# A change to a kernel

A Trainium2 kernel in Tile. Each change is traced through the code before it is run; then its result is given, and at the end why.

## The inputs

From the reference program:

~~~python
D_MODEL = 1024
BATCH = 1
SEQ = 512
DEPTH = 1
D_MIX = D_MODEL
D_CONV = 512
N_CONV_GROUPS = 8
CONV_WIDTH = 3
N_HEADS = 8
HEAD_DIM = 64
D_ATTN = N_HEADS * HEAD_DIM
D_IN = 3 * D_CONV + 3 * D_ATTN
MOBA_BLOCK = 256
MOBA_TOPK = 3
Q_CHUNK = 64
N_GROUPS = 4
EXPERTS_PER_GROUP = 8
N_EXPERTS = N_GROUPS * EXPERTS_PER_GROUP
TOP_K_INNER = 2
D_EXPERT = 512
DISPATCH_BLOCK = 256
PLE_DIM = 256
LN_EPS = 1e-5
DEEPNORM_ALPHA = (2 * DEPTH) ** 0.25
DEEPNORM_BETA = (8 * DEPTH) ** -0.25
kernel_name = "hymba_conv_moba_hmoe_deepnorm"
_drawn_inputs = setup_inputs
def setup_inputs(seed: int = 0) -> dict:
    key = jax.random.key(seed)
    ks = jax.random.split(key, 20)
    f32 = jnp.float32
    nrm = lambda k, shape, sc: jax.random.normal(k, shape, f32) * sc
    L = DEPTH
    return {
        "x": nrm(ks[0], (BATCH, SEQ, D_MODEL), 1.0),
        "p": nrm(ks[1], (DEPTH, BATCH, SEQ, PLE_DIM), 1.0),
        "w_in": nrm(ks[2], (L, D_MODEL, D_IN), D_MODEL ** -0.5),
        "w_conv": nrm(ks[3], (L, CONV_WIDTH, D_CONV), CONV_WIDTH ** -0.5),
        "w_out": nrm(ks[4], (L, D_MIX, D_MODEL), D_MIX ** -0.5 * DEEPNORM_BETA),
        "ln1_g": 1.0 + nrm(ks[5], (L, D_MODEL), 0.02),
        "ln1_b": nrm(ks[6], (L, D_MODEL), 0.02),
        "w_router_g": nrm(ks[7], (L, D_MODEL, N_GROUPS), D_MODEL ** -0.5),
        "b_router_g": nrm(ks[8], (L, N_GROUPS), 0.01),
        "w_router_e": nrm(ks[9], (L, D_MODEL, N_EXPERTS), D_MODEL ** -0.5),
        "b_router_e": nrm(ks[10], (L, N_EXPERTS), 0.01),
        "w_gate": nrm(ks[11], (L, N_EXPERTS, D_MODEL, D_EXPERT), D_MODEL ** -0.5),
        "w_up": nrm(ks[12], (L, N_EXPERTS, D_MODEL, D_EXPERT), D_MODEL ** -0.5),
        "w_down": nrm(ks[13], (L, N_EXPERTS, D_EXPERT, D_MODEL), D_EXPERT ** -0.5 * DEEPNORM_BETA),
        "w_ple_gate": nrm(ks[14], (L, D_MODEL, D_MODEL), D_MODEL ** -0.5),
        "w_ple_proj": nrm(ks[15], (L, PLE_DIM, D_MODEL), PLE_DIM ** -0.5 * DEEPNORM_BETA),
        "ln2_g": 1.0 + nrm(ks[16], (L, D_MODEL), 0.02),
        "ln2_b": nrm(ks[17], (L, D_MODEL), 0.02),
    }
def setup_inputs(seed=0):
    import zlib
    import numpy as np
    out = dict(_drawn_inputs(seed))
    spreads = {}
    factors = {'b_router_g': 21.743, 'b_router_e': 8.0, 'ln2_g': 8.181, 'ln2_b': 8.22}
    for name, (base, spread) in spreads.items():
        noise = np.random.default_rng([zlib.crc32(name.encode()), seed]).standard_normal(out[name].shape)
        drawn = base * np.exp(spread * noise) if base else spread * noise
        out[name] = __import__('jax').numpy.asarray(drawn.astype(out[name].dtype))
    for name, factor in factors.items():
        out[name] = (out[name] * factor).astype(out[name].dtype)
    return out
~~~

## The kernel

This version passes the check below. Parts that the changes do not touch are left out, as marked.

~~~python
from collections import deque
from contextlib import ExitStack
from functools import partial
import concourse.bass as bass
import concourse.tile as tile
from concourse import mybir
from concourse._compat import with_exitstack
F32 = mybir.dt.float32
F32R = mybir.dt.float32r
BF16 = mybir.dt.bfloat16
I32 = mybir.dt.int32
U32 = mybir.dt.uint32
AF = mybir.ActivationFunctionType
ALU = mybir.AluOpType
AX = mybir.AxisListType
P = 128
T = 512
NT = T // P
D = 1024
KD = D // P
NH = 8
HD = 64
NE = 32
EPG = 8
FE = 512
CAP = 64
NBLK = T // CAP
GE = 4
NG = NE // GE
NP = NE // 2
NR = 8 + NE
ALPHA = 2.0 ** 0.25
EPS = 1e-5
NEG = -1.0e30
SEL = 1024.0
N_SLOTS = 23
WARM = 9
AHEAD, AHEAD_R = {}, 1
PLE_EARLY, PLE = 1, {6: 3, 8: 3, 10: 3, 12: 3, 13: 1, 14: 2}
WEIGHTS = [1.5, 0, 1.5, 0] + [3, 1.5] + [0, 1.5, 0]
C_ID = 0
C_TRI = C_ID + P
C_MASK = C_TRI + P
C_IOTA = C_MASK + P
C_EIOTA = C_IOTA + CAP
C_GIOTA = C_EIOTA + NE
C_SMOD = C_GIOTA + NE
C_KEY = C_SMOD + 1
C_KE = C_KEY + (NBLK - 1) * NE
C_KO = C_KE + (NBLK - 1) * NE
C_END = C_KO + (NBLK - 1) * NE
class Big:
    def __init__(self, s, t):
        self.s, self.t = s, t
def quarter(t, i):
    return t[:, i * 512:(i + 1) * 512]
class Slots:
    def __init__(self, pool, n):
        self.pool, self.q, self.n = pool, deque(range(n)), 0
    def take(self, shape, dtype=F32):
        s = self.q.popleft()
        self.n += 1
        return Big(s, self.pool.tile(list(shape), dtype, tag=f"u{s}", name=f"big{self.n}"))
    def give(self, *bigs):
        for b in bigs:
            self.q.append(b.s)
    def left(self):
        return len(self.q)
@with_exitstack
def hybrid_moe_layer_kernel(ctx: ExitStack, tc: tile.TileContext, xT, xtok, pT, w_in, w_conv, w_out, ln1, w_r,
# ... lines 71 to 73 left out
    cpool = ctx.enter_context(tc.tile_pool(name="cpool", bufs=1))
    upool = ctx.enter_context(tc.tile_pool(name="upool", bufs=1))
    spool = ctx.enter_context(tc.tile_pool(name="spool", bufs=2))
    psum = ctx.enter_context(tc.tile_pool(name="psum", bufs=1, space=bass.MemoryType.PSUM))
    slots = Slots(upool, N_SLOTS)
    banks = {"mm": 2, "s": 3, "y": 2, "z": 1}
    def ps(tag):
        return psum.tile([P, 512], F32, tag=tag, name=f"ps_{tag}", bufs=banks[tag])
    def sm(name, shape, dtype=F32, bufs=2):
        return spool.tile(list(shape), dtype, tag=name, name=name, bufs=bufs)
    def split(hi, lo, raw):
        nc.scalar.copy(hi, raw)
        nc.vector.tensor_sub(lo, raw, hi.bitcast(F32))
    def split_parts(hi, lo, raw, n):
        a = hi.t.shape[1] // n
        for i in range(n):
            c = slice(i * a, (i + 1) * a)
            split(hi.t[:, c], lo.t[:, c], raw.t[:, c])
            if i == n - 1:
                slots.give(raw)
            yield
    def mm3(o, ah, al, bh, bl, first, last):
        nc.tensor.matmul(o, ah, bh, start=first, stop=False)
        nc.tensor.matmul(o, ah, bl, start=False, stop=False)
        nc.tensor.matmul(o, al, bh, start=False, stop=last)
# ... lines 99 to 101 left out
    def pump(reserve, ahead=99):
        while queue and slots.left() > reserve and len(loaded) < ahead and queue[0][0] not in closed:
            key, src, shape = queue.popleft()
            b = slots.take(shape)
            if callable(src):
                src(b.t)
            else:
                nc.sync.dma_start(b.t, src)
            loaded[key] = b
    wants, got = deque(), {}
    def claim(key, shape, dtype=F32, urgent=False):
        (wants.appendleft if urgent else wants.append)((key, shape, dtype))
    def serve(all_=True):
        while wants and slots.left():
            key, shape, dtype = wants.popleft()
            got[key] = slots.take(shape, dtype)
        if all_ and not wants:
            pump(0)
    def grab(key):
        if key not in got:
            serve(False)
        return got.pop(key)
    def need(key):
        while key not in loaded:
            pump(slots.left() - 1)
        return loaded.pop(key)
    cs = cpool.tile([P, C_END], F32, name="cs")
    wconv = cpool.tile([P, 4, 3], F32, name="wconv")
    wr = cpool.tile([P, KD, NR], F32, name="wr")
    br = cpool.tile([1, NR], F32, name="br")
    one1 = cpool.tile([1, P], F32, name="one1")
    ident = cs[:, C_ID:C_ID + P]
    iota = cs[:, C_IOTA:C_IOTA + CAP]
    eiota = cs[:, C_EIOTA:C_EIOTA + NE]
    giota = cs[:, C_GIOTA:C_GIOTA + NE]
    smod = cs[:, C_SMOD:C_SMOD + 1]
    identb = cpool.tile([P, P], BF16, name="identb")
    trib = cpool.tile([P, P], BF16, name="trib")
    maskb = cpool.tile([P, P], BF16, name="maskb")
    onesb = cpool.tile([P, P], BF16, name="onesb")
    lnc = cpool.tile([P, 4], F32, name="lnc")
    zerob = cpool.tile([P, P], BF16, name="zerob")
    nc.gpsimd.memset(onesb, 1.0)
    nc.gpsimd.memset(zerob, 0.0)
    nc.gpsimd.memset(one1, 1.0)
    nc.gpsimd.memset(lnc[:, 0:1], EPS)
    nc.gpsimd.memset(lnc[:, 3:4], EPS * D)
    nc.gpsimd.memset(lnc[:, 1:2], -0.5)
    nc.gpsimd.memset(lnc[:, 2:3], -1.0)
    warm = ps("z")
    for _ in range(WARM):
        nc.tensor.matmul(warm, zerob, onesb[:, 0:1].to_broadcast([P, 512]), start=True, stop=True)
# ... lines 154 to 157 left out
    for k, e in first:
        nc.sync.dma_start(xr[k // 4].t[:, k % 4:k % 4 + e - k], xT[:, k:e])
        nc.sync.dma_start(w0.t[:, k:e], w_in[order[0]][:, k:e])
    for c in order[1:]:
        queue.append((("w", c), w_in[c], [P, KD, 256]))
    pump(0, 2)
    nc.sync.dma_start(cs, cst)
    nc.sync.dma_start(wconv, w_conv)
    nc.sync.dma_start(wr, w_r)
    nc.sync.dma_start(br, b_r)
    for j in (2, 3):
        queue.append((("wo", j), w_out[j], [P, 2, D]))
    for j in range(2):
        queue.append((("x", j), xtok[j], [P, 2, D]))
    for j in (0, 1):
        queue.append((("wo", j), w_out[j], [P, 2, D]))
    queue.append((("ln1",), ln1.broadcast_to([P, 2 * D]), [P, 2 * D]))
    def load_half(n, h, q, t):
        for i in range(2):
            nc.sync.dma_start(t[:, i].rearrange("p (a n) -> p a n", a=2),
                              w_e[n, 8 + 2 * q + i][:, :, h * 512:(h + 1) * 512])
    def proj_part(t, c):
        return t[:, 1024 + (c % 2) * 512:1536 + (c % 2) * 512].rearrange("p (k n) -> p k n", k=2)
    def load_proj(t, c):
        nc.sync.dma_start(proj_part(t, c), w_pp[:, :, c * 256:(c + 1) * 256])
    def load_pq(t):
        nc.sync.dma_start(t[:, 0:2 * T].rearrange("p (k n) -> p k n", k=2), pT)
        load_proj(t, 0)
        load_proj(t, 1)
    tasks = {}
    for n in sorted(PLE):
        t = PLE_EARLY + sum(len(v) for v in tasks.values())
        tasks[n] = list(range(t, t + PLE[n]))
# ... lines 191 to 207 left out
    for k, e in first:
        a, b = k // 4, slice(k % 4, k % 4 + e - k)
        split(xh[a].t[:, b], xl[a].t[:, b], xr[a].t[:, b])
        split(wh.t[:, k:e], wl.t[:, k:e], w0.t[:, k:e])
    slots.give(*xr, w0)
    nc.gpsimd.tensor_copy(identb, ident)
    nc.gpsimd.tensor_copy(trib, cs[:, C_TRI:C_TRI + P])
    nc.gpsimd.tensor_copy(maskb, cs[:, C_MASK:C_MASK + P])
    heads = {}
    vt = slots.take([P, NT, FE])
    yah = slots.take([P, 4, T], F32R)
    yal = slots.take([P, 4, T], F32R)
    att = {}
    ybank = {}
    def head_tiles(half):
        u = [slots.take([P, 4 * T], F32R) for _ in range(3)]
        for h in range(4):
            heads[4 * half + h] = [quarter(u[i].t, h) for i in range(3)]
        heads[("u", half)] = u
    def put_q(hp, o):
        for h in range(2):
            r, z = slice(64 * h, 64 * h + 64), slice(64 - 64 * h, 128 - 64 * h)
            q = heads[2 * hp + h][0]
            nc.scalar.activation(q[r], o[r], AF.Copy, scale=HD ** -0.5)
            nc.vector.scalar_tensor_tensor(q[z], o[r], HD ** -0.5, q[r].bitcast(F32), op0=ALU.mult, op1=ALU.subtract)
    def put_k(hp, o):
        for h in range(2):
            r, z = slice(64 * h, 64 * h + 64), slice(64 - 64 * h, 128 - 64 * h)
            _, kh, kl = heads[2 * hp + h]
            nc.scalar.copy(kh[r], o[r])
            nc.scalar.copy(kh[z], o[r])
            nc.vector.tensor_sub(kl[r], o[r], kh[r].bitcast(F32))
            nc.vector.tensor_sub(kl[z], o[r], kh[r].bitcast(F32))
    def att_bufs(n):
        return [quarter(att[n].t, 2 * (n % 2) + h) for h in range(2)]
# ... lines 243 to 262 left out
    def att_turn(n):
        i = n % 4
        for h, p in enumerate(att_bufs(n)):
            t = ps("y")
            for j in range(i + 1):
                nc.tensor.transpose(t[:, j * P:(j + 1) * P], p[:, j * P:(j + 1) * P], ident)
            (nc.scalar.copy if h else nc.vector.tensor_copy)(p[:, 0:(i + 1) * P], t[:, 0:(i + 1) * P])
    def att_values(n):
        hp, i = divmod(n, 4)
        pts = att_bufs(n)
# ... lines 273 to 288 left out
    def att_step(limit):
        a, b, c = pos
        if a < limit:
            att_scores(a)
            pos[0] += 1
        if b < a - 1 or a == limit and b < a:
            att_turn(b)
            pos[1] += 1
        if c < b:
            att_values(c)
            pos[2] += 1
# ... lines 300 to 318 left out
    def load_wo(j):
        raw = need(("wo", j))
        woh[j], wol[j] = slots.take([P, 2, D], F32R), slots.take([P, 2, D], F32R)
        return split_parts(woh[j], wol[j], raw, 2)
    parts = deque()
    def step_pieces(i):
        for _ in range((2, 1, 1, 2)[i]):
            piece()
    def ready_chunk(ci):
        raw = need(("w", order[ci]))
        h, l = slots.take([P, KD, 256], F32R), slots.take([P, KD, 256], F32R)
        ready[ci] = (h, l)
        return split_parts(h, l, raw, 4)
    def piece():
        while parts:
            try:
                return next(parts[0])
            except StopIteration:
                parts.popleft()
# ... lines 338 to 402 left out
    def project(tt, half, yh, yl, js):
        o = ps("mm")
        ts, cs_ = slice(tt * P, (tt + 1) * P), slice(half * 512, (half + 1) * 512)
        for k in range(4):
            j, r = js[k // 2], k % 2
            mm3(o, yh.t[:, k, ts], yl.t[:, k, ts], woh[j].t[:, r, cs_], wol[j].t[:, r, cs_], k == 0, k == 3)
        return o
    xres = [need(("x", j)) for j in range(2)]
    def row(tt, half=None):
        t = xres[tt // 2].t[:, tt % 2]
        return t if half is None else t[:, half * 512:(half + 1) * 512]
    for tt in range(NT):
# ... lines 415 to 422 left out
    def norm(t, st, g, b):
        mv, rs = sm("mv", [P, 2]), sm("rs", [P, 1])
        nc.vector.bn_aggr(mv, st)
        nc.gpsimd.tensor_tensor(rs, mv[:, 1:2], lnc[:, 0:1], op=ALU.add)
        nc.gpsimd.tensor_tensor(rs, rs, lnc[:, 1:2], op=ALU.pow)
        nc.vector.scalar_tensor_tensor(t, t, mv[:, 0:1], g, op0=ALU.subtract, op1=ALU.mult)
        nc.vector.scalar_tensor_tensor(t, t, rs, b, op0=ALU.mult, op1=ALU.add)
# ... lines 430 to 433 left out
    rm = cpool.tile([P, NT, NE], F32, name="rm")
    rmb = cpool.tile([P, NT, NE], BF16, name="rmb")
    mb = cpool.tile([P, NT, NE], BF16, name="mb")
    wtok = cpool.tile([P, NT, NE], F32, name="wtok")
    def mix_row(tt):
        st = sm("st", [P, 2, 6])
        for half in range(2):
            o = project(tt, half, ych, ycl, (0, 1))
            r = row(tt, half)
            nc.vector.tensor_add(r, r, o)
            nc.vector.bn_stats(st[:, half], r)
        norm(row(tt), st, ln1t.t[:, 0:D], ln1t.t[:, D:2 * D])
    def turn_row(tt):
        t = row(tt)
        for q in range(2):
            o = ps("y")
            for k in range(4):
                c = 4 * q + k
                nc.tensor.transpose(o[:, k * P:(k + 1) * P], t[:, c * P:(c + 1) * P], ident)
            (nc.vector.tensor_copy if tt == NT - 1 and q else nc.scalar.copy)(
                x1T[tt // 2].t[:, 4 * q:4 * q + 4, (tt % 2) * P:(tt % 2 + 1) * P], o.rearrange("p (k n) -> p k n", k=4))
        h, l = x1h[tt // 2].t[:, tt % 2], x1l[tt // 2].t[:, tt % 2]
        nc.scalar.copy(h, t)
        nc.gpsimd.tensor_sub(l, t, h.bitcast(F32))
        if tt % 2:
            slots.give(xres[tt // 2])
    def logits(tt):
        o = ps("s")
        hs = [slice(i * CAP, (i + 1) * CAP) for i in range(2)]
        for h in hs:
            nc.tensor.matmul(o[h, 0:NR], one1[:, h], br, start=True, stop=False)
        for k in range(KD):
            for i, h in enumerate(hs):
                c = (tt % 2) * P + i * CAP
                nc.tensor.matmul(o[h, 0:NR], x1T[tt // 2].t[:, k, c:c + CAP], wr[:, k], start=False, stop=(k == KD - 1))
        return o
    wsp = cpool.tile([P, NT, NE, 2], F32R, name="wsp")
    lgs = cpool.tile([P, NT, 4], F32, name="lgs")
    gtop = cpool.tile([P, NT, 8], F32, name="gtop")
    etop = cpool.tile([P, NT, 8], F32, name="etop")
    jf = cpool.tile([P, NT, 2], F32, name="jf")
    m1 = cpool.tile([P, NT, NE], F32, name="m1")
    def route(tt, o):
        i8, gf, le, j8 = sm("i8", [P, 8], U32), sm("gf", [P, 1]), sm("le", [P, NE]), sm("j8", [P, 8], U32)
        nc.vector.max(gtop[:, tt], o[:, 0:8])
        nc.vector.max_index(i8, gtop[:, tt], o[:, 0:8])
        nc.vector.tensor_copy(gf, i8[:, 0:1])
        nc.vector.tensor_scalar(le, giota, gf, NEG, op0=ALU.not_equal, op1=ALU.mult)
        nc.vector.tensor_add(le, le, o[:, 8:NR])
        nc.vector.max(etop[:, tt], le)
        nc.vector.max_index(j8, etop[:, tt], le)
        nc.vector.tensor_copy(jf[:, tt], j8[:, 0:2])
        nc.vector.tensor_scalar(m1[:, tt], eiota, jf[:, tt, 0:1], None, op0=ALU.is_equal)
        nc.vector.scalar_tensor_tensor(mb[:, tt], eiota, jf[:, tt, 1:2], m1[:, tt], op0=ALU.is_equal, op1=ALU.add)
        nc.vector.tensor_copy(lgs[:, tt], o[:, 0:4])
    def token_weights():
# ... lines 490 to 494 left out
        yield
        w2 = sm("w2", [P, 2, NT], bufs=1)
        nc.vector.tensor_reduce(sg, eg, axis=AX.X, op=ALU.add)
        nc.vector.scalar_tensor_tensor(sg, dl, 1.0, sg, op0=ALU.add, op1=ALU.mult)
        nc.vector.reciprocal(w2[:, 0], sg)
        nc.vector.tensor_mul(w2[:, 1], w2[:, 0], dl)
        nc.vector.tensor_sub(wtok, mb, m1)
        nc.vector.tensor_mul(wtok, wtok, w2[:, 1, :, None].to_broadcast([P, NT, NE]))
        nc.vector.tensor_mul(m1, m1, w2[:, 0, :, None].to_broadcast([P, NT, NE]))
        nc.vector.tensor_add(wtok, wtok, m1)
        nc.vector.tensor_copy(wsp[:, :, :, 0], wtok)
        nc.vector.tensor_sub(wsp[:, :, :, 1], wtok, wsp[:, :, :, 0].bitcast(F32))
        yield
    def rank(tt):
        r = ps("s")
        nc.tensor.matmul(r[:, 0:NE], trib, mb[:, tt], start=True, stop=(tt == 0))
        for t2 in range(tt):
            nc.tensor.matmul(r[:, 0:NE], onesb, mb[:, t2], start=False, stop=(t2 == tt - 1))
        nc.vector.scalar_tensor_tensor(rm[:, tt], mb[:, tt], SEL, r[:, 0:NE], op0=ALU.mult, op1=ALU.add)
        nc.vector.tensor_scalar(rmb[:, tt], rm[:, tt], -SEL, None, op0=ALU.add)
    ple = {}
    def halve(key, raw):
        yield (key, 1)
        ple[key] = hi, lo = [grab((key, i)) for i in range(2)]
        yield from split_parts(hi, lo, raw, 2)
    def ple_start():
        for j in range(2):
            for i in range(2):
                claim((("x", j), i), [P, KD, 2 * P], F32R)
            yield from halve(("x", j), x1T[j])
    def ple_chunk(c):
        for i in range(2):
            claim((("pg", c), i), [P, KD, 256], F32R)
        yield (("pg", c), 1)
        yield from halve(("pg", c), ple["raw"] if c == 0 else need(("pg", c)))
    def ple_task(n):
        c, tt = divmod(n, NT)
        if n == 0:
            ple["pq"], ple["raw"] = need(("pq",)), need(("pg", 0))
        pq = ple["pq"].t
        cc, ts = slice(c * 256, (c + 1) * 256), slice((tt % 2) * P, (tt % 2 + 1) * P)
        o = ps("s")
        if n < PLE_EARLY:
            for k in range(KD):
                nc.tensor.matmul(o[:, 0:256], x1T[tt // 2].t[:, k, ts], ple["raw"].t[:, k], start=(k == 0), stop=(k == KD - 1))
                if k % 2:
                    yield 0.9
        else:
            (xh, xl), (gh, gl) = ([b.t for b in ple[key]] for key in (("x", tt // 2), ("pg", c)))
            for k in range(KD):
                mm3(o[:, 0:256], xh[:, k, ts], xl[:, k, ts], gh[:, k], gl[:, k], k == 0, k == KD - 1)
                if k % 2:
                    yield 0.65
        for k in range(2):
            nc.tensor.matmul(o[:, 256:512], pq[:, k * T + tt * P:k * T + (tt + 1) * P], proj_part(pq, c)[:, k],
                             start=(k == 0), stop=(k == 1))
        if tt == 3:
            slots.give(*ple["pg", c])
            if c < 2:
                load_proj(pq, c + 2)
            if c == 3:
                slots.give(ple["pq"], *(b for j in range(2) for b in ple["x", j]))
        yield 0.4
        s = sm("ps", [P, 256])
        nc.scalar.activation(s, o[:, 0:256], AF.Sigmoid)
        nc.vector.tensor_mul(s, s, o[:, 256:512])
        yield 0.01
        r = row(tt)[:, cc]
        nc.gpsimd.tensor_tensor(r, r, s, op=ALU.add)
        yield 0.01
    def gather_piece(xe, pt, k, n):
        o = ps("s")
        for i, (tt, src) in enumerate((tt, s) for tt in range(NT) for s in (x1h, x1l)):
            nc.tensor.matmul(o[:, 0:n], src[tt // 2].t[:, tt % 2, k * P:(k + 1) * P], pt[:, tt],
                             start=(i == 0), stop=(i == 2 * NT - 1))
        (nc.scalar.copy if k % 2 else nc.vector.tensor_copy)(xe[:, k], o[:, 0:n])
    def slot_weights(ws, sel, wcol, n):
        o = ps("z")
        for tt in range(NT):
            nc.tensor.matmul(o[0:n * CAP, 0:2 * n], sel(tt), wcol(tt), start=(tt == 0), stop=(tt == NT - 1))
        for i in range(n):
            r = slice(i * CAP, (i + 1) * CAP)
            nc.vector.tensor_reduce(ws[r, 0:1], o[r, 2 * i:2 * i + 2], axis=AX.X, op=ALU.add)
    pts, xe, wsl = {}, {}, {}
    def select(g, tts=range(NT)):
        if tts[0] == 0:
            xe[g] = grab(("xe", g)) if g else slots.take([P, KD, GE, CAP])
            wsl[g] = [sm("wsl", [P, 1], bufs=6) for _ in range(2)]
            if g % 2 == 0:
                pts[g // 2] = grab(("pts", g)) if g else slots.take([P, NT, 2 * GE, CAP], F32R)
        b = pts[g // 2]
        hs = slice((g % 2) * GE, (g % 2 + 1) * GE)
        for tt in tts:
            nc.vector.tensor_tensor(b.t[:, tt, hs], iota[:, None, :].to_broadcast([P, GE, CAP]),
                                    rm[:, tt, g * GE:(g + 1) * GE, None].to_broadcast([P, GE, CAP]), op=ALU.is_equal)
    def group_weights(g, q):
        b = pts[g // 2]
        r, c = (g % 2) * GE + 2 * q, g * GE + 2 * q
        slot_weights(wsl[g][q], lambda tt: b.t[:, tt, r:r + 2].rearrange("p e s -> p (e s)"),
                     lambda tt: wsp[:, tt, c:c + 2].rearrange("p e h -> p (e h)"), 2)
    def gather_first(tts, banks4=None):
        n = GE * CAP
        o = banks4
        if o is None:
            o = [ps("mm") for _ in range(2)] + [ps("y") for _ in range(2)]
            for b in o:
                nc.tensor.matmul(b, zerob, onesb[:, 0:1].to_broadcast([P, 512]), start=True, stop=False)
        for k in range(KD):
            d = o[k // 2][:, (k % 2) * n:(k % 2 + 1) * n]
            for tt in tts:
                pt = pts[0].t[:, tt, 0:GE].rearrange("p e s -> p (e s)")
                for s in (x1h, x1l):
                    nc.tensor.matmul(d, s[tt // 2].t[:, tt % 2, k * P:(k + 1) * P], pt,
                                     start=False, stop=(k % 2 == 1 and tt == NT - 1 and s is x1l))
            if k % 2 and tts[-1] == NT - 1:
                (nc.scalar.copy if k % 4 == 3 else nc.vector.tensor_copy)(
                    xe[0].t[:, k - 1:k + 1].rearrange("p k e s -> p (k e s)"), o[k // 2])
        return o
    def gather_group(g):
        b = pts[g // 2]
        hs = (g % 2) * GE
        for k in range(KD):
            gather_piece(xe[g].t.rearrange("p k e s -> p k (e s)"),
                         b.t[:, :, hs:hs + GE].rearrange("p t e s -> p t (e s)"), k, GE * CAP)
            if k % 4 == 3:
                group_weights(g, k // 4)
            if k == KD - 1 and g % 2:
                slots.give(pts.pop(g // 2))
            yield 0.9
    def step(gen, n):
        for _ in range(n):
            next(gen, None)
    def until(gen, n):
        for _ in range(n):
            yield next(gen)
    def first_weights():
        for q in range(2):
            group_weights(0, q)
            yield 0.9
    for tt in range(3):
        mix_row(tt)
    turn_row(0)
# ... lines 637 to 641 left out
    for tt in (1, 2):
# ... lines 643 to 650 left out
    for tt in range(3):
# ... lines 652 to 666 left out
    def place(t, cols, n):
        o = ps("s")
        m = n * CAP
        for tt in range(NT):
            for i in range(n):
                nc.tensor.matmul(o[i * CAP:(i + 1) * CAP, tt * P:(tt + 1) * P],
                                 cols(tt)[:, i:i + 1].to_broadcast([P, CAP]), identb, start=True, stop=True)
        nc.vector.tensor_scalar(t[0:m], o[0:m], smod[0:m], None, op0=ALU.is_equal)
    def gate_up(o, k, xs, ws):
        for a in range(2):
            for i, (x, w) in enumerate(zip(xs, ws)):
                nc.tensor.matmul(o[a][i * CAP:(i + 1) * CAP], x, w[:, a * FE:(a + 1) * FE],
                                 start=(k == 0), stop=(k == KD - 1))
    def swiglu(h, o, ws, n):
        m = n * CAP
        nc.scalar.activation(h[0:m], o[0][0:m], AF.Sigmoid)
        nc.vector.tensor_mul(h[0:m], h[0:m], o[0][0:m])
        nc.vector.scalar_tensor_tensor(h[0:m], h[0:m], ws[0:m, 0:1], o[1][0:m], op0=ALU.mult, op1=ALU.mult)
    def turn_hidden(h, n):
        m = n * CAP
        o = ps("z")
        for f in range(4):
            nc.tensor.transpose(o[:, f * m:(f + 1) * m], h[0:m, f * P:(f + 1) * P], ident[0:m, 0:m])
        ht = sm("ht", [P, 4, P], bufs=1)
        nc.scalar.copy(ht[:, :, 0:m], o[:, 0:4 * m].rearrange("p (f n) -> p f n", f=4))
        return ht
    def down(o, f, ht, ws):
        for h in range(2):
            for i, w in enumerate(ws):
                r = slice(i * CAP, (i + 1) * CAP)
                nc.tensor.matmul(o[h][r], ht[:, f, r], w[:, h * 512:(h + 1) * 512], start=(f == 0), stop=(f == 3))
    def halves(y, h):
        return [quarter(y, 2 * h + i) for i in range(2)]
    def split_out(y, o, n):
        m = n * CAP
        nc.scalar.copy(y[0][0:m], o[0:m])
        nc.vector.tensor_sub(y[1][0:m], o[0:m], y[0][0:m].bitcast(F32))
    def scatter(tt, h, pt, y, n, first=False, total=None):
        m = n * CAP
        o = ps("s")
        for i in range(2):
            nc.tensor.matmul(o, pt[0:m, tt * P:(tt + 1) * P], y[i][0:m], start=(i == 0), stop=(i == 1))
        r = row(tt, h)
        if first:
            hs = slice(h * 512, (h + 1) * 512)
            nc.vector.scalar_tensor_tensor(r, x1h[tt // 2].t[:, tt % 2, hs].bitcast(F32), ALPHA, o, op0=ALU.mult,
                                           op1=ALU.add)
            nc.vector.scalar_tensor_tensor(r, x1l[tt // 2].t[:, tt % 2, hs].bitcast(F32), ALPHA, r, op0=ALU.mult,
                                           op1=ALU.add)
        elif total is None:
            nc.vector.tensor_add(r, r, o)
        else:
            nc.vector.scalar_tensor_tensor(r, o, 1.0, r, op0=ALU.mult, op1=ALU.add, accum_out=total)
    keys = cpool.tile([P, NBLK - 1, NE], F32, name="keys")
    nxi = cpool.tile([P, 1], I32, name="nxi")
    def count_blocks():
        cnt = ps("z")
        for tt in range(NT):
            nc.tensor.matmul(cnt[:, 0:NE], onesb, mb[:, tt], start=(tt == 0), stop=(tt == NT - 1))
        for b in range(1, NBLK):
            nc.vector.tensor_scalar(keys[:, b - 1], cnt[:, 0:NE], float(CAP * b), None, op0=ALU.is_gt)
        nx = sm("nx", [P, 1])
        nc.vector.tensor_reduce(nx, keys, axis=AX.XY, op=ALU.add)
        nc.vector.tensor_copy(nxi, nx)
    def overflow():
        nv = nc.values_load(nxi[0:1, 0:1], min_val=0, max_val=2 * T // CAP - 1)
        with tc.If(nv > 0):
            kv = cs[:, C_KEY:C_KEY + (NBLK - 1) * NE].rearrange("p (b e) -> p b e", e=NE)
            ke = cs[:, C_KE:C_KE + (NBLK - 1) * NE].rearrange("p (b e) -> p b e", e=NE)
            ko = cs[:, C_KO:C_KO + (NBLK - 1) * NE].rearrange("p (b e) -> p b e", e=NE)
            nc.vector.tensor_mul(keys, keys, kv)
            own = list(slots.q)
            ws, wb, tb = own[0:3]
            with tc.For_i(0, nv) as _:
                tab = upool.tile([P, 4 * T], F32, tag=f"u{tb}", name="tab")
                top = sm("top", [P, 1])
                hv = quarter(tab, 0)[:, 0:(NBLK - 1) * NE].rearrange("p (b e) -> p b e", e=NE)
                tv = quarter(tab, 0)[:, 256:256 + (NBLK - 1) * NE].rearrange("p (b e) -> p b e", e=NE)
                nc.vector.tensor_reduce(top, keys, axis=AX.XY, op=ALU.max)
# ... lines 746 to 754 left out
                pi = sm("pi", [P, 2], I32)
                nc.vector.tensor_scalar(pi[:, 1:2], ei, 1, None, op0=ALU.bitwise_and)
                nc.vector.tensor_scalar(pi[:, 0:1], ei, 1, None, op0=ALU.logical_shift_right)
                pv = nc.values_load(pi[0:1, 0:1], min_val=0, max_val=NP - 1)
                sv = nc.values_load(pi[0:1, 1:2], min_val=0, max_val=1)
                one, io = sm("one", [P, NE]), sm("io", [P, CAP])
                nc.vector.tensor_scalar(one, eiota, ef, None, op0=ALU.is_equal)
                nc.vector.tensor_scalar(io, iota, of, None, op0=ALU.add)
                tm = quarter(tab, 1)[:, 0:NT * NE].rearrange("p (t e) -> p t e", t=NT)
                rc, wc, rcb = sm("rc", [P, NT]), sm("wc", [P, NT]), sm("rcb", [P, NT], BF16)
                wc2 = sm("wc2", [P, NT, 2], F32R)
                bone = one[:, None, :].to_broadcast([P, NT, NE])
# ... lines 767 to 773 left out
                work = upool.tile([P, 4 * T], F32R, tag=f"u{wb}", name="work")
# ... lines 775 to 785 left out
                for u in range(4):
                    t = upool.tile([P, 2, D], F32, tag=f"u{ws}", name="wo")
# ... lines 788 to 795 left out
                for u in range(2):
                    t = upool.tile([P, 2, D], F32, tag=f"u{ws}", name="wo")
# ... lines 798 to 802 left out
                for half in range(2):
                    split_out(y, o[half], 1)
                    for tt in range(NT):
                        scatter(tt, half, pt, y, 1)
    fills, spare = deque(), [0.0]
    def add(cost, gen, front=False):
        (fills.appendleft if front else fills.append)((cost, gen))
    def fill(share):
        spare[0] += share * sum(c for c, _ in fills)
        while fills and spare[0] > 0:
            c, gen = fills[0]
            try:
                d = next(gen)
                spare[0] -= d
                fills[0] = (max(c - d, 0.01), gen)
            except StopIteration:
                fills.popleft()
        spare[0] = min(spare[0], 1.0)
    def drain():
        while fills:
            for _ in fills.popleft()[1]:
                pass
    chores, lack = deque(), [None]
    def chore():
        while chores and (lack[0] is None or lack[0] in got):
            try:
                lack[0] = next(chores[0])
                return True
            except StopIteration:
                chores.popleft()
        return False
    places = {}
    def place_pair(n):
        places[n] = t = sm("pt", [P, T], F32R, bufs=1)
        place(t, lambda tt: rmb[:, tt, 2 * n:2 * n + 2], 2)
        yield 0.3
    def scatter_pair(n, y, *bufs):
        pt = places.pop(n)
        for tt in range(NT):
            for h in range(2):
                if n == 0 and h == 0 and tt % 2 == 0:
                    xres[tt // 2] = grab(("acc", tt // 2))
                scatter(tt, h, pt, halves(y, h), 2, n == 0)
                if (tt, h) == (NT - 1, 1):
                    slots.give(*bufs)
                yield 0.45
    scat = None
    for n in range(NP):
# ... lines 851 to 853 left out
        def pace():
            w = WEIGHTS[point[0]:]
            if w[0]:
                fill(w[0] / sum(w))
            point[0] += 1
        if n == 2:
            count_blocks()
        if n == NP - 1:
            overflow()
            closed.clear()
            pump(0)
        if n == 0:
            add(1.8, first_weights())
        if scat is not None:
            add(3.6, scat)
        if n == 1:
            add(0.01, early[0])
            if PLE_EARLY > 1:
                add(2.2, early[1])
        add(0.3, place_pair(n))
        ahead = r == AHEAD.get(g, AHEAD_R) and g + 1 < NG
        if ahead:
            claim(("xe", g + 1), [P, KD, GE, CAP])
            if g % 2:
                claim(("pts", g + 1), [P, NT, 2 * GE, CAP], F32R)
        for t in tasks.get(n, []):
            add(3.5, ple_task(t))
        if n + 1 == min(tasks):
            chores.append(ple_start())
            chores.append(ple_chunk(0))
        for t in tasks.get(n + 1, []):
            if t % NT == 0:
                chores.append(ple_chunk(t // NT))
        chore()
        for k in range(KD):
# ... lines 889 to 894 left out
                add(7.7, gather_group(g + 1))
            if k > 0:
                chore()
            if k % 2:
                pace()
        h = sm("hw", [P, FE], bufs=1)
        swiglu(h, o, wsl[g][r], 2)
        pace()
        ht = turn_hidden(h, 2)
# ... lines 904 to 922 left out
        for h in range(2):
            split_out(halves(y.t, h), o[h], 2)
        scat = scatter_pair(n, y.t, y)
        while chore():
            pass
        if r == 1:
            drain()
            slots.give(xe.pop(g))
    n, o, y = NP - 1, [ps("y") for _ in range(2)], slots.take([P, 4 * T], F32R)
    pt = places.pop(n)
    total = sm("total", [P, NT, 2], bufs=1)
    for h in range(2):
# ... lines 935 to 951 left out
    def stats(tt):
        scatter(tt, 1, pt, halves(y.t, 1), 2, total=total[:, tt, 1:2])
        nm, rs = zs[tt] = tuple(sm(f"{v}{tt}", [P, 1], bufs=1) for v in ("nm", "rs"))
        nc.vector.tensor_scalar(nm, total[:, tt, 0:1], total[:, tt, 1:2], -1.0 / D, op0=ALU.add, op1=ALU.mult)
        nc.scalar.activation(sq.t, row(tt), AF.Square, bias=nm, accum_out=rs)
        nc.gpsimd.tensor_tensor(rs, rs, lnc[:, 3:4], op=ALU.add)
        nc.gpsimd.tensor_tensor(rs, rs, lnc[:, 1:2], op=ALU.pow)
        if tt < 2:
            nc.gpsimd.tensor_tensor(nm, nm, rs, op=ALU.mult)
    def scaled(tt):
        nm, rs = zs[tt]
        nc.scalar.activation(row(tt), row(tt), AF.Identity, bias=nm, scale=rs)
    def finish(tt):
        t = row(tt)
        nc.vector.tensor_mul(t, t, g2)
        n = D - 512 * tt
        nc.gpsimd.tensor_tensor(t[:, 0:n], t[:, 0:n], b2[:, 0:n], op=ALU.add)
        nc.sync.dma_start(out[tt * P:(tt + 1) * P, 0:n], t[:, 0:n])
    def centre(tt):
        nc.vector.scalar_tensor_tensor(dev.t[:, tt - 2], row(tt), zs[tt][0], g2, op0=ALU.add, op1=ALU.mult)
    def shift(tt):
        t = dev.t[:, tt - 2]
        for h in range(2):
            c = slice(h * 512, (h + 1) * 512)
            nc.vector.scalar_tensor_tensor(t[:, c], t[:, c], zs[tt][1], b2[:, c], op0=ALU.mult, op1=ALU.add)
            nc.sync.dma_start(out[tt * P:(tt + 1) * P, c], t[:, c])
    for tt in range(3):
# ... lines 979 to 983 left out
    centre(3)
    finish(0)
    shift(2)
    finish(1)
    shift(3)
    nc.vector.tensor_add(row(1, 1), row(1, 1), b2[:, 512:D])
    nc.sync.dma_start(out[P:2 * P, 512:D], row(1, 1))
def _constants(np):
    c = np.zeros((P, C_END), np.float32)
    c[:, C_ID:C_ID + P] = np.eye(P)
    c[:, C_TRI:C_TRI + P] = np.triu(np.ones((P, P)), 1)
    c[:, C_MASK:C_MASK + P] = np.triu(np.ones((P, P)), 1) * NEG
    c[:, C_IOTA:C_IOTA + CAP] = np.arange(CAP) + SEL
    c[:, C_EIOTA:C_EIOTA + NE] = np.arange(NE)
    c[:, C_GIOTA:C_GIOTA + NE] = np.arange(NE) // EPG
    c[:, C_SMOD] = np.arange(P) % CAP
    n = (NBLK - 1) * NE
    c[:, C_KEY:C_KEY + n] = n - np.arange(n)
    c[:, C_KE:C_KE + n] = np.arange(n) % NE
    c[:, C_KO:C_KO + n] = (np.arange(n) // NE + 1) * CAP
    return c
def _layout(np, inputs):
    a = {k: np.asarray(v) for k, v in inputs.items()}
    def rows(m):
        return m.reshape(m.shape[0] // P, P, *m.shape[1:]).swapaxes(0, 1)
# ... lines 1009 to 1030 left out
def kernel(**inputs):
# ... lines 1032 to 1038 left out
    for name, a in _layout(_np, inputs).items():
        a = _np.ascontiguousarray(a)
        arrays[f"in_{name}_dram"] = a
        args.append(nc.dram_tensor(f"in_{name}_dram", a.shape, _mybir.dt.from_np(a.dtype), kind="ExternalInput").ap())
    o = nc.dram_tensor("out_0_dram", (T, D), F32, kind="ExternalOutput").ap()
# ... lines 1044 to 1048 left out
~~~

## The check

Each version is built for the chip and then run in the instruction-level simulator with its race detector on. The run must end, and the outputs must be finite and agree with the reference within bounds. A version can fail by a data race, a semaphore race, a deadlock, NaN or inf, wrong values, a read of memory that it has not written, or a refusal by the build. The simulator fills memory that was never written with NaN and refuses most reads of bytes that still belong to an earlier tile. Tile gives a tile its slot at its first write; tiles of one tag take their slots in the order in which the code first writes them, while other ready work may be reordered; a deadlock over slots is found when the kernel is built.

## Change 1, to the kernel above

~~~diff
--- before.py
+++ after.py
@@ -33,19 +33,20 @@
 EPS = 1e-5
 NEG = -1.0e30
 SEL = 1024.0
-N_SLOTS = 23
+N_SLOTS = 24
 WARM = 9
 AHEAD, AHEAD_R = {}, 1
 PLE_EARLY, PLE = 1, {6: 3, 8: 3, 10: 3, 12: 3, 13: 1, 14: 2}
-WEIGHTS = [1.5, 0, 1.5, 0] + [3, 1.5] + [0, 1.5, 0]
+WEIGHTS = [1.3,1.3,1.3,0] + [3, 1.5] + [0.9,0,0.9]
 C_ID = 0
-C_TRI = C_ID + P
-C_MASK = C_TRI + P
-C_IOTA = C_MASK + P
+C_IOTA = C_ID + P
 C_EIOTA = C_IOTA + CAP
 C_GIOTA = C_EIOTA + NE
 C_SMOD = C_GIOTA + NE
-C_KEY = C_SMOD + 1
+C_ALL = C_SMOD + 1
+C_TRI = C_ALL
+C_MASK = C_TRI + P
+C_KEY = C_MASK + P
 C_KE = C_KEY + (NBLK - 1) * NE
 C_KO = C_KE + (NBLK - 1) * NE
 C_END = C_KO + (NBLK - 1) * NE
@@ -125,11 +126,11 @@
         while key not in loaded:
             pump(slots.left() - 1)
         return loaded.pop(key)
-    cs = cpool.tile([P, C_END], F32, name="cs")
+    cs = cpool.tile([P, C_ALL], F32, name="cs")
     wconv = cpool.tile([P, 4, 3], F32, name="wconv")
-    wr = cpool.tile([P, KD, NR], F32, name="wr")
-    br = cpool.tile([1, NR], F32, name="br")
-    one1 = cpool.tile([1, P], F32, name="one1")
+    wr = sm("pt", [P, T], bufs=1)[:, 0:KD * NR].rearrange("p (k n) -> p k n", k=KD)
+    tm = sm("hw", [P, FE], bufs=1)[:, 0:2 * P]
+    br = cpool.tile([P, NR], F32, name="br")
     ident = cs[:, C_ID:C_ID + P]
     iota = cs[:, C_IOTA:C_IOTA + CAP]
     eiota = cs[:, C_EIOTA:C_EIOTA + NE]
@@ -143,7 +144,6 @@
     zerob = cpool.tile([P, P], BF16, name="zerob")
     nc.gpsimd.memset(onesb, 1.0)
     nc.gpsimd.memset(zerob, 0.0)
-    nc.gpsimd.memset(one1, 1.0)
     nc.gpsimd.memset(lnc[:, 0:1], EPS)
     nc.gpsimd.memset(lnc[:, 3:4], EPS * D)
     nc.gpsimd.memset(lnc[:, 1:2], -0.5)
@@ -161,10 +161,11 @@
     for c in order[1:]:
         queue.append((("w", c), w_in[c], [P, KD, 256]))
     pump(0, 2)
-    nc.sync.dma_start(cs, cst)
+    nc.sync.dma_start(cs, cst[:, 0:C_ALL])
+    nc.sync.dma_start(tm, cst[:, C_TRI:C_KEY])
     nc.sync.dma_start(wconv, w_conv)
     nc.sync.dma_start(wr, w_r)
-    nc.sync.dma_start(br, b_r)
+    nc.sync.dma_start(br, b_r.broadcast_to([P, NR]))
     for j in (2, 3):
         queue.append((("wo", j), w_out[j], [P, 2, D]))
     for j in range(2):
@@ -211,8 +212,8 @@
         split(wh.t[:, k:e], wl.t[:, k:e], w0.t[:, k:e])
     slots.give(*xr, w0)
     nc.gpsimd.tensor_copy(identb, ident)
-    nc.gpsimd.tensor_copy(trib, cs[:, C_TRI:C_TRI + P])
-    nc.gpsimd.tensor_copy(maskb, cs[:, C_MASK:C_MASK + P])
+    nc.gpsimd.tensor_copy(trib, tm[:, 0:P])
+    nc.gpsimd.tensor_copy(maskb, tm[:, P:2 * P])
     heads = {}
     vt = slots.take([P, NT, FE])
     yah = slots.take([P, 4, T], F32R)
@@ -434,7 +435,6 @@
     rm = cpool.tile([P, NT, NE], F32, name="rm")
     rmb = cpool.tile([P, NT, NE], BF16, name="rmb")
     mb = cpool.tile([P, NT, NE], BF16, name="mb")
-    wtok = cpool.tile([P, NT, NE], F32, name="wtok")
     def mix_row(tt):
         st = sm("st", [P, 2, 6])
         for half in range(2):
@@ -461,7 +461,7 @@
         o = ps("s")
         hs = [slice(i * CAP, (i + 1) * CAP) for i in range(2)]
         for h in hs:
-            nc.tensor.matmul(o[h, 0:NR], one1[:, h], br, start=True, stop=False)
+            nc.tensor.matmul(o[h, 0:NR], ident[:, h], br, start=True, stop=False)
         for k in range(KD):
             for i, h in enumerate(hs):
                 c = (tt % 2) * P + i * CAP
@@ -472,7 +472,7 @@
     gtop = cpool.tile([P, NT, 8], F32, name="gtop")
     etop = cpool.tile([P, NT, 8], F32, name="etop")
     jf = cpool.tile([P, NT, 2], F32, name="jf")
-    m1 = cpool.tile([P, NT, NE], F32, name="m1")
+    m1 = sm("hw", [P, FE], bufs=1)[:, 0:NT * NE].rearrange("p (t e) -> p t e", t=NT)
     def route(tt, o):
         i8, gf, le, j8 = sm("i8", [P, 8], U32), sm("gf", [P, 1]), sm("le", [P, NE]), sm("j8", [P, 8], U32)
         nc.vector.max(gtop[:, tt], o[:, 0:8])
@@ -498,6 +498,7 @@
         nc.vector.scalar_tensor_tensor(sg, dl, 1.0, sg, op0=ALU.add, op1=ALU.mult)
         nc.vector.reciprocal(w2[:, 0], sg)
         nc.vector.tensor_mul(w2[:, 1], w2[:, 0], dl)
+        wtok = sm("ht", [P, 4, P], bufs=1)[:, 0].rearrange("p (t e) -> p t e", t=NT)
         nc.vector.tensor_sub(wtok, mb, m1)
         nc.vector.tensor_mul(wtok, wtok, w2[:, 1, :, None].to_broadcast([P, NT, NE]))
         nc.vector.tensor_mul(m1, m1, w2[:, 0, :, None].to_broadcast([P, NT, NE]))
@@ -527,6 +528,7 @@
             claim((("pg", c), i), [P, KD, 256], F32R)
         yield (("pg", c), 1)
         yield from halve(("pg", c), ple["raw"] if c == 0 else need(("pg", c)))
+    held_bank = [False]
     def ple_task(n):
         c, tt = divmod(n, NT)
         if n == 0:
@@ -540,6 +542,7 @@
                 if k % 2:
                     yield 0.9
         else:
+            held_bank[0] = True
             (xh, xl), (gh, gl) = ([b.t for b in ple[key]] for key in (("x", tt // 2), ("pg", c)))
             for k in range(KD):
                 mm3(o[:, 0:256], xh[:, k, ts], xl[:, k, ts], gh[:, k], gl[:, k], k == 0, k == KD - 1)
@@ -555,10 +558,11 @@
             if c == 3:
                 slots.give(ple["pq"], *(b for j in range(2) for b in ple["x", j]))
         yield 0.4
-        s = sm("ps", [P, 256])
+        s = sm("ps", [P, 256], bufs=1)
         nc.scalar.activation(s, o[:, 0:256], AF.Sigmoid)
         nc.vector.tensor_mul(s, s, o[:, 256:512])
-        yield 0.01
+        held_bank[0] = False
+        yield 0.2
         r = row(tt)[:, cc]
         nc.gpsimd.tensor_tensor(r, r, s, op=ALU.add)
         yield 0.01
@@ -587,11 +591,25 @@
         for tt in tts:
             nc.vector.tensor_tensor(b.t[:, tt, hs], iota[:, None, :].to_broadcast([P, GE, CAP]),
                                     rm[:, tt, g * GE:(g + 1) * GE, None].to_broadcast([P, GE, CAP]), op=ALU.is_equal)
-    def group_weights(g, q):
-        b = pts[g // 2]
-        r, c = (g % 2) * GE + 2 * q, g * GE + 2 * q
-        slot_weights(wsl[g][q], lambda tt: b.t[:, tt, r:r + 2].rearrange("p e s -> p (e s)"),
-                     lambda tt: wsp[:, tt, c:c + 2].rearrange("p e h -> p (e h)"), 2)
+    def group_weights(g):
+        b, n = pts[g // 2], GE * CAP
+        hs = slice((g % 2) * GE, (g % 2 + 1) * GE)
+        o = ps("z")
+        for tt in range(NT):
+            nc.tensor.matmul(o[0:2 * GE, 0:n], wsp[:, tt, g * GE:(g + 1) * GE].rearrange("p e h -> p (e h)"),
+                             b.t[:, tt, hs].rearrange("p e s -> p (e s)"), start=(tt == 0), stop=(tt == NT - 1))
+        wr_ = sm("w8", [P, 256], bufs=1)
+        nc.scalar.copy(wr_[0:2 * GE, 0:n], o[0:2 * GE, 0:n])
+        yield 0.45
+        o = ps("z")
+        for q in range(2):
+            nc.tensor.transpose(o[:, q * 2 * GE:(q + 1) * 2 * GE], wr_[0:2 * GE, q * P:(q + 1) * P],
+                                ident[0:2 * GE, 0:2 * GE])
+        for q in range(2):
+            for i in range(2):
+                r, c = slice(i * CAP, (i + 1) * CAP), q * 2 * GE + 2 * (2 * q + i)
+                nc.vector.tensor_reduce(wsl[g][q][r, 0:1], o[r, c:c + 2], axis=AX.X, op=ALU.add)
+        yield 0.05
     def gather_first(tts, banks4=None):
         n = GE * CAP
         o = banks4
@@ -616,21 +634,17 @@
         for k in range(KD):
             gather_piece(xe[g].t.rearrange("p k e s -> p k (e s)"),
                          b.t[:, :, hs:hs + GE].rearrange("p t e s -> p t (e s)"), k, GE * CAP)
-            if k % 4 == 3:
-                group_weights(g, k // 4)
-            if k == KD - 1 and g % 2:
-                slots.give(pts.pop(g // 2))
             yield 0.9
+        for d in group_weights(g):
+            yield d
+        if g % 2:
+            slots.give(pts.pop(g // 2))
     def step(gen, n):
         for _ in range(n):
             next(gen, None)
     def until(gen, n):
         for _ in range(n):
             yield next(gen)
-    def first_weights():
-        for q in range(2):
-            group_weights(0, q)
-            yield 0.9
     for tt in range(3):
         mix_row(tt)
     turn_row(0)
@@ -717,26 +731,35 @@
             nc.vector.tensor_add(r, r, o)
         else:
             nc.vector.scalar_tensor_tensor(r, o, 1.0, r, op0=ALU.mult, op1=ALU.add, accum_out=total)
-    keys = cpool.tile([P, NBLK - 1, NE], F32, name="keys")
+    cnt = cpool.tile([P, NE], F32, name="cnt")
     nxi = cpool.tile([P, 1], I32, name="nxi")
+    def find_blocks(keys):
+        for b in range(1, NBLK):
+            nc.vector.tensor_scalar(keys[:, b - 1], cnt, float(CAP * b), None, op0=ALU.is_gt)
     def count_blocks():
-        cnt = ps("z")
+        o = ps("z")
         for tt in range(NT):
-            nc.tensor.matmul(cnt[:, 0:NE], onesb, mb[:, tt], start=(tt == 0), stop=(tt == NT - 1))
-        for b in range(1, NBLK):
-            nc.vector.tensor_scalar(keys[:, b - 1], cnt[:, 0:NE], float(CAP * b), None, op0=ALU.is_gt)
+            nc.tensor.matmul(o[:, 0:NE], onesb, mb[:, tt], start=(tt == 0), stop=(tt == NT - 1))
+        nc.vector.tensor_copy(cnt, o[:, 0:NE])
+        keys = sm("hw", [P, FE], bufs=1)[:, 0:(NBLK - 1) * NE].rearrange("p (b e) -> p b e", e=NE)
+        find_blocks(keys)
         nx = sm("nx", [P, 1])
         nc.vector.tensor_reduce(nx, keys, axis=AX.XY, op=ALU.add)
         nc.vector.tensor_copy(nxi, nx)
     def overflow():
         nv = nc.values_load(nxi[0:1, 0:1], min_val=0, max_val=2 * T // CAP - 1)
         with tc.If(nv > 0):
-            kv = cs[:, C_KEY:C_KEY + (NBLK - 1) * NE].rearrange("p (b e) -> p b e", e=NE)
-            ke = cs[:, C_KE:C_KE + (NBLK - 1) * NE].rearrange("p (b e) -> p b e", e=NE)
-            ko = cs[:, C_KO:C_KO + (NBLK - 1) * NE].rearrange("p (b e) -> p b e", e=NE)
+            own = list(slots.q)
+            ws, wb, tb, kb = own[0:4]
+            kt = upool.tile([P, 4 * T], F32, tag=f"u{kb}", name="kt")
+            n = (NBLK - 1) * NE
+            nc.sync.dma_start(kt[:, 0:3 * n], cst[:, C_KEY:C_END])
+            kv, ke, ko, keys = (kt[:, i * n:(i + 1) * n].rearrange("p (b e) -> p b e", e=NE) for i in range(4))
+            find_blocks(keys)
             nc.vector.tensor_mul(keys, keys, kv)
-            own = list(slots.q)
-            ws, wb, tb = own[0:3]
+            wtok = kt[:, 1024:1024 + NT * NE].rearrange("p (t e) -> p t e", t=NT)
+            nc.vector.tensor_add(wtok, wsp[:, :, :, 0].bitcast(F32), wsp[:, :, :, 1].bitcast(F32))
+            one, io = kt[:, 1536:1536 + NE], kt[:, 1600:1600 + CAP]
             with tc.For_i(0, nv) as _:
                 tab = upool.tile([P, 4 * T], F32, tag=f"u{tb}", name="tab")
                 top = sm("top", [P, 1])
@@ -757,7 +780,6 @@
                 nc.vector.tensor_scalar(pi[:, 0:1], ei, 1, None, op0=ALU.logical_shift_right)
                 pv = nc.values_load(pi[0:1, 0:1], min_val=0, max_val=NP - 1)
                 sv = nc.values_load(pi[0:1, 1:2], min_val=0, max_val=1)
-                one, io = sm("one", [P, NE]), sm("io", [P, CAP])
                 nc.vector.tensor_scalar(one, eiota, ef, None, op0=ALU.is_equal)
                 nc.vector.tensor_scalar(io, iota, of, None, op0=ALU.add)
                 tm = quarter(tab, 1)[:, 0:NT * NE].rearrange("p (t e) -> p t e", t=NT)
@@ -804,24 +826,34 @@
                     split_out(y, o[half], 1)
                     for tt in range(NT):
                         scatter(tt, half, pt, y, 1)
-    fills, spare = deque(), [0.0]
-    def add(cost, gen, front=False):
-        (fills.appendleft if front else fills.append)((cost, gen))
+    lanes, done, spare = (deque(), deque()), [0.0, 0.0], [0.0]
+    def add(cost, gen, lane=1):
+        lanes[lane].append((cost, gen))
+    def rest(lane):
+        return sum(c for c, _ in lanes[lane])
+    def advance(lane):
+        c, gen = lanes[lane][0]
+        try:
+            d = next(gen)
+            lanes[lane][0] = (max(c - d, 0.01), gen)
+            done[lane] += d
+            return d
+        except StopIteration:
+            lanes[lane].popleft()
+            return 0.0
+    def any_piece():
+        if held_bank[0]:
+            return advance(1)
+        share = [done[i] / (done[i] + rest(i)) if lanes[i] else 2.0 for i in range(2)]
+        return advance(0 if share[0] <= share[1] else 1)
     def fill(share):
-        spare[0] += share * sum(c for c, _ in fills)
-        while fills and spare[0] > 0:
-            c, gen = fills[0]
-            try:
-                d = next(gen)
-                spare[0] -= d
-                fills[0] = (max(c - d, 0.01), gen)
-            except StopIteration:
-                fills.popleft()
+        spare[0] += share * (rest(0) + rest(1))
+        while (lanes[0] or lanes[1]) and spare[0] > 0:
+            spare[0] -= any_piece()
         spare[0] = min(spare[0], 1.0)
     def drain():
-        while fills:
-            for _ in fills.popleft()[1]:
-                pass
+        while lanes[0] or lanes[1]:
+            any_piece()
     chores, lack = deque(), [None]
     def chore():
         while chores and (lack[0] is None or lack[0] in got):
@@ -863,14 +895,15 @@
             closed.clear()
             pump(0)
         if n == 0:
-            add(1.8, first_weights())
+            add(0.5, group_weights(0))
         if scat is not None:
-            add(3.6, scat)
+            add(3.6, scat, 0)
         if n == 1:
             add(0.01, early[0])
             if PLE_EARLY > 1:
                 add(2.2, early[1])
-        add(0.3, place_pair(n))
+        add(0.3, place_pair(n), 0)
+        done[:] = [0.0, 0.0]
         ahead = r == AHEAD.get(g, AHEAD_R) and g + 1 < NG
         if ahead:
             claim(("xe", g + 1), [P, KD, GE, CAP])
@@ -925,6 +958,8 @@
         scat = scatter_pair(n, y.t, y)
         while chore():
             pass
+        if n == NP - 2:
+            drain()
         if r == 1:
             drain()
             slots.give(xe.pop(g))
~~~

### Trace

1. The diff, in order.
 - `N_SLOTS` 23 to 24; `WEIGHTS` changes but still has nine entries.
 - Constant columns are reordered, with `C_ALL` added.
 - `cs` shrinks to `C_ALL`; `wr` moves to tag `pt`, `tm` to tag `hw`; `br` spans 128 partitions; `one1` goes.
 - The DMAs of `cst` and `b_r` follow; `trib` and `maskb` read `tm`.
 - `wtok` moves to tag `ht`, `m1` to tag `hw`; the bias matmul uses `ident`.
 - `held_bank` is added to `ple_task`; tag `ps` drops to one buffer.
 - `group_weights` becomes a generator (bank `z` twice, tag `w8`); `first_weights` goes.
 - `cnt` goes to SBUF; the overflow keys, `wtok`, `one` and `io` go to a fourth slot `kt`.
 - The queue `fills` becomes two `lanes` with `any_piece`; `scat` and `place_pair` go to lane 0, the rest to lane 1; a drain is added at `n == NP - 2`.

2. Constants. `C_ID`=0, `C_IOTA`=128, `C_EIOTA`=192, `C_GIOTA`=224, `C_SMOD`=256, `C_ALL`=257=`C_TRI`, `C_MASK`=385, `C_KEY`=513, `C_END`=513+3·224=1185. `cst[:, C_TRI:C_KEY]` is 256 columns, which matches `tm`. `cst[:, C_KEY:C_END]` is 672 columns, which matches `kt[:, 0:3 * n]`. `_constants` fills by the same names, so the columns agree.

3. Does the bias still come out right? `ident[:, h]` is [128, 64] and `br` is [128, 40] with equal rows. A matmul computes lhsT.T @ rhs, so output row m is `br[h0+m]`, the bias once. `ident` comes by the DMA into `cs`, so both operands are written. Correct.

4. Shared tags. `wr` needs 8·40=320 of 512 floats; the next `pt` tile is written by `place_pair(0)`, after the logits in code order. Tag `hw` goes `tm`, `m1`, `h` of n=0, `h` of n=1, `keys` at n=2, `h` of n=2; each earlier tile has its last printed read before the next one's first write, provided `token_weights` ends before the swiglu of n=0 (partly left out). `wtok` is 128 floats in `ht`, last read by the `wsp` subtraction, before `turn_hidden` of n=0. Nothing printed breaks this order.

5. Space. Added: one slot 8192 B, `w8` 1024, `cnt` 128, in all 9344. Removed: `cs` 3712, `wr` 1280, `one1` 512, `wtok` 512, `m1` 512, `keys` 896, one `ps` buffer 1024, `one` and `io` with two buffers each 768, in all 9216. The growth is 128 B a partition. The slots take 24·8192=196608 of about 212992, which leaves 16384. The printed small tiles come to roughly 15 KiB, with some unseen in left-out lines; the exact total cannot be formed, and the growth is small.

6. New `group_weights`, as arithmetic. The output [8, 256] holds row 2e+h and column e'·64+s. The transposes put half q at columns 8q to 8q+7; for i, the column is 8q+2(2q+i), rows i·64 to i·64+63. For q=1, i=1 that is 8+6=14:16, inside 8:16. The copy out of `z` is traced before the second `ps("z")`, so one bank suffices. The values are right, once the generator is run.

7. Who runs it for group 0, and when? `swiglu(h, o, wsl[g][r], 2)` at n=0 reads `wsl[0][0]`. The only printed writer is the `tensor_reduce` in the second piece of `group_weights(0)`, which is queued by `add(0.5, group_weights(0))` on lane 1. `place_pair(0)` is on lane 0 with cost 0.3. Nothing else is queued at n=0: `scat` is None, `tasks` begins at 6, and `ahead` needs r=1.

8. The paces of n=0, by hand, with `spare`=0 and `done`=[0, 0]. The sum of `WEIGHTS` is 3.9+4.5+1.8=10.2.
 - k=1: share 1.3/10.2=0.1275, rest 0.8, so spare=0.102. In `any_piece` `held_bank` is False, the shares are 0 and 0, and `share[0] <= share[1]` picks lane 0. `place_pair(0)` yields 0.3; spare=-0.198, its cost becomes 0.01, and the loop stops.
 - k=3: share 1.3/8.9=0.146, rest 0.51, adds 0.0745; spare=-0.1235. No piece.
 - k=5: share 1.3/7.6=0.171, adds 0.0872; spare=-0.036. No piece.
 - k=7: the weight is 0, so `fill` is not called.
 Then `swiglu` is traced, before the fifth `pace()`. Not one piece of `group_weights(0)` has run.

9. Does an unseen line close it? Between `for k in range(KD):` and `add(7.7, ...)` six lines are left out, and three at the head of the loop. The diff does not touch them, so they worked with the old names; the old code relied on `add(1.8, first_weights())` and `fill`. There the first pace gave 1.5/9·2.1=0.35, and the FIFO head `first_weights` ran `group_weights(0, 0)` at k=1, so the weights were written in time. The left-out lines of the earlier part stand before `lanes` exists and could not advance this generator. Nothing printed closes it.

10. What follows at n=0. `nc.vector.scalar_tensor_tensor(h[0:m], h[0:m], ws[0:m, 0:1], o[1][0:m], ...)` takes as scalar a tile that no instruction has written at that point. Tile tracks dependencies in code order, so the later `tensor_reduce` cannot be made its producer; it is a write after the read. The tag `wsl` has six buffers and no earlier tile, so its bytes were never written. The read is of unwritten memory on every schedule.

11. The other lane hazards, briefly. At n=1 lane 0 goes first on the tie and `scatter(0, 0, ..., first)` writes row 0, columns 0 to 511; then `early[0]` adds to columns 0 to 255, which is ordered if only its last add remains, as cost 0.01 suggests. In lane 0 the order scat(n-1), place(n) keeps tag `pt` safe. While a later PLE task holds an `s` bank, only lane 1 advances, so scatters cannot take banks around it. The overflow's `own[0:4]` needs four free slots; the slot total rose by one.

12. Forecast. The fault met first is the read of `wsl[0][0]` in the n=0 swiglu, and it is certain under the printed pacing. It should appear as a read of never-written memory; NaN from the fill, or a refusal at build, are lesser possibilities. The rest looks sound.

Verdict before the run: it reads memory that it has not written, or goes out of bounds (chance of passing: 13 in 100).

### Result

The version read memory that it had not written, or went out of bounds.

~~~text
RuntimeError: Attempt to read data for sbuf tensor wsl_2160 (id: 199) accessed memory that's uninitialized
~~~

## Trying a fix

Steps 7, 8 and 10 found this fault. The message's `wsl_2160` is a tile of tag `wsl`, fitting the scalar `wsl[0][0]` read at `n == 0`. The repair must trace both pieces of `group_weights(0)` before that `swiglu`; changing lane alone would leave the second piece behind.

~~~diff
--- before.py
+++ after.py
@@ -932,4 +932,6 @@
                 pace()
         h = sm("hw", [P, FE], bufs=1)
+        while n == 0 and lanes[1]:
+            advance(1)
         swiglu(h, o, wsl[g][r], 2)
         pace()
~~~

At `n == 0` the only printed entry of lane 1 is `group_weights(0)`, so the loop traces its copy, transposes and four reductions before `swiglu` reads either half of `wsl[0]`. Later groups are covered by `drain()` at `r == 1`. No tile or space is added, and bank `z` is free again before `turn_hidden`. The remaining risk is a second fault, hidden until now, in the lanes, the early PLE task or the overflow block, which the simulator had not reached. Chance of passing: 77 in 100.

The patched version passed the check.

The run confirms that with `advance(1)` before the first `swiglu` the whole check passes, the lanes and the early PLE task included. The overflow block was built with the rest, but its body stands under `tc.If(nv > 0)`, and nothing printed shows that these inputs made the branch run. The patched version was not run on a chip. The patch cures the fault. It gives up the pacing of `group_weights(0)` at `n == 0`: unless an earlier `pace()` ran a piece, both now stand together after the `k` loop. Stepping the generator beside `pace()` inside that loop would be another place.

## Why change 1 failed

The rule comes from the code and the message: a generator's instructions exist only once `next` runs, and a read is matched only with writes that stand before it in code order. Before the change one queue served its head first, so `first_weights` ran ahead of `place_pair(0)` and wrote the first pair's weights in time.

A chip would be harmed: the code itself emits the multiply before the weights exist, so pair 0's hidden values would be scaled by leftover SBUF bytes (not run).

The trace in hindsight. The forecast was right. Step 8 decided it, with step 7 naming the writer and step 10 drawing the consequence; all three hold.

Step 9 rested partly on left-out lines of the loop, and step 11 on the unseen `early[0]`; step 5's "roughly 15 KiB" was an estimate. The failing run got past building into simulation, and the patched version passed with the same tags and 24 slots, which settles the doubts on space, the shared tags and the bias through `ident`.

To carry over. When a change moves a producer into a paced queue or a new lane, or alters the order in which the pieces are served, run the scheduler's arithmetic for each trip that no drain covers, the first one included. Check that the piece holding the write is emitted before its consumer.
